# A change to a kernel

A Trainium2 kernel in Tile. Each change is traced through the code before it is run; then its result is given, and at the end why.

## The inputs

From the reference program:

~~~python
D_MODEL = 2048
BATCH = 1
SEQ = 256
DEPTH = 1
DEC_BATCH = 8
DEC_SEQ = 8
PAST_LEN = 1024
PAGE_SIZE = 128
D_MIX = D_MODEL
D_HEAD_ATT = 64
D_ATT = D_MIX // 4
H_ATT = D_ATT // D_HEAD_ATT
Q_BLOCK = 128
D_SSD = D_MIX // 2
P_SSD = 64
H_SSD = D_SSD // P_SSD
G_SSD = 2
E_SSD = H_SSD // G_SSD
N_SSD = 128
SSD_CONV_W = 4
SSD_CONV_DIM = D_SSD + 2 * G_SSD * N_SSD
SSD_CHUNK = 128
C_CONF = D_MIX - D_ATT - D_SSD
CONF_W = 31
D_FF = 128 * ((8 * D_MODEL // 3 + 127) // 128)
FFN_CONV_W = 3
D_IN = 3 * D_ATT + D_SSD + SSD_CONV_DIM + H_SSD + 2 * C_CONF
EPS = 1e-6
kernel_name = "hybrid_stickbreak_ssd_conformer_step"
_first_inputs = setup_inputs
_narrow_inputs = setup_inputs
~~~

The reference program's inputs, by name, type and shape:

~~~text
x_prompt: float32 [1, 256, 2048]
x_sample: float32 [8, 8, 2048]
cache_k: float32 [1, 80, 128, 8, 64]
cache_v: float32 [1, 80, 128, 8, 64]
state_ssm: float32 [1, 8, 16, 64, 128]
state_ssd_conv: float32 [1, 8, 3, 1536]
state_conf_conv: float32 [1, 8, 30, 512]
state_ffn_conv: float32 [1, 8, 2, 5504]
page_table: int32 [8, 8]
norm_mix_g: float32 [1, 2048]
w_in: float32 [1, 2048, 5136]
att_logit_bias: float32 [1, 8]
att_norm_g: float32 [1, 512]
ssd_conv_w: float32 [1, 4, 1536]
ssd_conv_b: float32 [1, 1536]
ssd_dt_bias: float32 [1, 16]
ssd_a_log: float32 [1, 16]
ssd_d: float32 [1, 16]
ssd_norm_g: float32 [1, 1024]
conf_conv_w: float32 [1, 31, 512]
conf_conv_b: float32 [1, 512]
conf_ln_g: float32 [1, 512]
conf_ln_b: float32 [1, 512]
w_out: float32 [1, 2048, 2048]
norm_ffn_g: float32 [1, 2048]
w_up: float32 [1, 2048, 11008]
ffn_conv_w: float32 [1, 3, 5504]
ffn_conv_b: float32 [1, 5504]
w_down: float32 [1, 5504, 2048]
norm_final_g: float32 [2048]
~~~

## The kernel

This version passes the check below. Parts that the changes do not touch are left out, as marked.

~~~python
from contextlib import ExitStack
import numpy as np
import concourse.bass as bass
import concourse.bacc as bacc
import concourse.tile as tile
from concourse import mybir
from concourse.bass_utils import run_bass_kernel_spmd
F32 = mybir.dt.float32
F32R = mybir.dt.float32r
I32 = mybir.dt.int32
U32 = mybir.dt.uint32
AF = mybir.ActivationFunctionType
ALU = mybir.AluOpType
PSUM = bass.MemoryType.PSUM
P = 128
NT = 320
NS = 64
DM = 2048
KC = 16
FC = 43
EPS = 1e-6
NEG = -32768.0
RSQ0 = float(0x5F3759DF)
PAGES = 8
POOL = 80
RAWB, HIB, KVB = 4, 3, 2
GRP = [3, 8, 8, 8, 8, 8]
TT = [(0, 64), (64, 128), (192, 128)]
COLS = [("gffn", 16), ("gfin", 16), ("gatt", 4), ("sw", 48), ("sb", 12), ("sd", 8),
        ("gssd", 8), ("cw", 124), ("cb", 4), ("clg", 4), ("clb", 4), ("fw", 129), ("fb", 43),
        ("abias", 8), ("arow", 1), ("dtb", 16), ("alog", 16)]
COFF = {}
_o = 0
# ... lines 34 to 36 left out
NCOL = _o
def body(ctx, tc, a):
    nc = tc.nc
    V, S, T, G, D = nc.vector, nc.scalar, nc.tensor, nc.gpsimd, nc.sync
    def pool(name, bufs=1, space=None):
        if space is None:
            return ctx.enter_context(tc.tile_pool(name=name, bufs=bufs))
        return ctx.enter_context(tc.tile_pool(name=name, bufs=bufs, space=space))
    cp = pool("cp")
    wp = pool("wp")
    big = pool("big")
    rot = pool("rot")
    psm = pool("psm", 2, PSUM)
    psx = pool("psx", 4, PSUM)
    ones = cp.tile([P, P], F32, name="ones")
    nc.vector.memset(ones, 1.0)
    uid = [0]
    def nm(s):
        uid[0] += 1
        return f"{s}{uid[0]}"
    def mm(out, lhsT, rhs, start=False, stop=False):
        T.matmul(out, lhsT, rhs, start=start, stop=stop, skip_group_check=True)
    def tt(e, out, x, y, op):
        e.tensor_tensor(out=out, in0=x, in1=y, op=op)
    def stt(e, out, x, s, y, op0, op1):
        if e is G:
            assert op0 == ALU.mult and s == 1.0
            return tt(e, out, x, y, op1)
        e.scalar_tensor_tensor(out=out, in0=x, scalar=s, in1=y, op0=op0, op1=op1)
    def ts(e, out, x, s1, op0, s2=None, op1=None):
        if op1 is None:
            e.tensor_scalar(out, x, s1, None, op0=op0)
        else:
            e.tensor_scalar(out, x, s1, s2, op0=op0, op1=op1)
    def act(out, x, f, bias=0.0, scale=1.0):
        S.activation(out, x, f, bias=bias, scale=scale)
    def f32(x):
        return x.bitcast(F32)
    with tc.high_priority():
        warm = psx.tile([P, 512], F32, tag="mx", name="warm")
        for i in range(9):
            mm(warm[:, 0:P], ones, ones, start=True, stop=True)
    def t10(name, dt=F32):
        return big.tile([P, 8, NT], dt, tag="T10", name=name, bufs=8)
    x0 = [t10("x0a"), t10("x0b")]
    gm = cp.tile([P, KC], F32, name="gm")
    with tc.high_priority():
        D.dma_start(out=gm, in_=a["gm"])
    def xload(c, n):
        with tc.high_priority():
            D.dma_start(out=x0[c // 8][:, c % 8:c % 8 + n, :], in_=a["x"][:, c:c + n, :])
    with tc.high_priority():
        act(cp.tile([P, 1], F32, name="t0"), ones[:, 0:1], AF.Copy)
        raw0, lo0, hi0 = (wp.tile([P, 1024], F32 if n == "raw" else F32R, tag=n, name=nm(n), bufs=RAWB if n == "raw" else HIB)
                          for n in ("raw", "lo", "hi"))
        cut0 = [slice(0, 256), slice(256, 1024)]
        D.dma_start(out=raw0[:, cut0[0]], in_=a["w_in"][0, 0][:, cut0[0]])
        tc.keep_in_program_order(D.dma_start(out=x0[0][:, 0:1, :], in_=a["x"][:, 0:1, :]))
        tc.keep_in_program_order(D.dma_start(out=raw0[:, cut0[1]], in_=a["w_in"][0, 0][:, cut0[1]]))
        tc.keep_in_program_order(D.dma_start(out=x0[0][:, 1:2, :], in_=a["x"][:, 1:2, :]))
    cols = cp.tile([P, NCOL], F32, name="cols")
    def col(n, i=0, w=1):
        o = COFF[n][0]
        return cols[:, o + i:o + i + w]
    def wgran(src, nk, e=V):
        with tc.high_priority():
            raw = wp.tile([P, 1024], F32, tag="raw", name=nm("raw"), bufs=RAWB)
            lo = wp.tile([P, 1024], F32R, tag="lo", name=nm("lo"), bufs=HIB)
            hi = wp.tile([P, 1024], F32R, tag="hi", name=nm("hi"), bufs=HIB)
            n = nk * P
            D.dma_start(out=raw[:, :n], in_=src)
            act(hi[:, :n], raw[:, :n], AF.Copy)
            tt(e, lo[:, :n], raw[:, :n], f32(hi[:, :n]), ALU.subtract)
        return hi, lo, nk
    gens, done = [], []
    def spawn(g):
        gens.append(g)
        return g
    now = [0]
    def tick():
        now[0] += 1
        for g in list(gens):
            try:
                next(g)
            except StopIteration:
                gens.remove(g)
    def drain(*gs):
        while any(g in gens for g in gs):
            tick()
    def part(ps, gran, xh, xl, first, last):
        hi, lo, nk = gran
        for k in range(nk):
            h = hi[:, k * P:(k + 1) * P]
            l = lo[:, k * P:(k + 1) * P]
            mm(ps, h, xh[:, k, :], start=(first and k == 0))
            mm(ps, h, xl[:, k, :])
            mm(ps, l, xh[:, k, :], stop=(last and k == nk - 1))
            if k in (3, 7):
                tick()
    def mains(ps, parts):
        for i, (g, xh, xl) in enumerate(parts):
            part(ps, g, xh, xl, i == 0, i == len(parts) - 1)
    def pmain():
        return psm.tile([P, NT], F32, tag="mm", name=nm("mm"))
    def pmix(n=512):
        return psx.tile([P, n], F32, tag="mx", name=nm("mx"))
    def pav():
        return psx.tile([P, 512], F32, tag="av", name=nm("av"), bufs=2)
    def t320(n="t"):
        return rot.tile([P, NT], F32, tag="t320", name=nm(n), bufs=4)
    def rsq(ps, n, d, tag, wide=None):
# ... lines 148 to 150 left out
        else:
            v = rot.tile([P, n], F32, tag="rs_v" + tag, name=nm("v"))
            ri = rot.tile([P, n], I32, tag="rs_r" + tag, name=nm("r"))
            q = rot.tile([P, n], F32, tag="rs_q" + tag, name=nm("q"))
            r = ri.bitcast(F32)
        ts(V, v, ps, 1.0 / d, ALU.mult, EPS, ALU.add)
        V.tensor_scalar(ri, v.bitcast(I32), 1, None, op0=ALU.arith_shift_right)
        ts(V, ri, ri, -1.0, ALU.mult, RSQ0, ALU.add)
        for _ in range(3):
            tt(V, q, r, r, ALU.mult)
            stt(V, q, q, -0.5, v, ALU.mult, ALU.mult)
            stt(V, r, q, 1.5, r, ALU.add, ALU.mult)
        return r
    TS3 = [0, 64, 192]
    def tok_sum(ps, sq, start, stop):
        for i, t0 in enumerate(TS3):
            mm(ps[:, i:i + 1], sq[:, t0:t0 + P], one1, start=(start and i == 0), stop=stop)
    def tok_bcast(ps, r):
        for i, (t0, n) in enumerate(TT):
            mm(ps[:, t0:t0 + n], r[:, i:i + 1].to_broadcast([P, P]), ident[:, :n], start=(i == 0), stop=(i == 2))
    def c2(t, c):
        return t[c // 8][:, c % 8]
    def rms_sum(acc, n=1):
        ps = pmix()
        tok_sum(ps, acc, True, True)
        return rsq(ps[:, 0:3], 3, DM * n, "1")
    def rms_rows(r):
        pb = pmix()
        tok_bcast(pb, r)
        rb = rot.tile([P, NT], F32, tag="rb1", name=nm("rb"))
        V.tensor_copy(rb, pb[:, :NT])
        return rb
    xh = [t10("xha", F32R), t10("xhb", F32R)]
    xl = [t10("xla", F32R), t10("xlb", F32R)]
    def xsplit(c, n):
        with tc.high_priority():
            for c in range(c, c + n):
                act(c2(xh, c), c2(x0, c), AF.Copy, scale=gm[:, c:c + 1])
                stt(V, c2(xl, c), c2(x0, c), gm[:, c:c + 1], f32(c2(xh, c)), ALU.mult, ALU.subtract)
    first = []
    with tc.high_priority():
        act(hi0[:, cut0[0]], raw0[:, cut0[0]], AF.Copy)
        act(c2(xh, 0), c2(x0, 0), AF.Copy, scale=gm[:, 0:1])
        tt(V, lo0[:, cut0[0]], raw0[:, cut0[0]], f32(hi0[:, cut0[0]]), ALU.subtract)
        stt(V, c2(xl, 0), c2(x0, 0), gm[:, 0:1], f32(c2(xh, 0)), ALU.mult, ALU.subtract)
        act(c2(xh, 1), c2(x0, 1), AF.Copy, scale=gm[:, 1:2])
        act(hi0[:, cut0[1]], raw0[:, cut0[1]], AF.Copy)
        stt(V, c2(xl, 1), c2(x0, 1), gm[:, 1:2], f32(c2(xh, 1)), ALU.mult, ALU.subtract)
        tt(V, lo0[:, cut0[1]], raw0[:, cut0[1]], f32(hi0[:, cut0[1]]), ALU.subtract)
    first.append((hi0, lo0, 8))
    def wfirst(g):
        first.append(wgran(a["w_in"][g // 2, g % 2], 8))
    xload(2, 2)
    wfirst(1)
    xsplit(2, 2)
    wfirst(2)
    xload(4, 2)
    xsplit(4, 2)
    xload(6, 2)
    xsplit(6, 2)
    wfirst(3)
    xload(8, 4)
    xload(12, 4)
    sqt = [t10("sqa"), t10("sqb")]
    for c in range(8):
        act(c2(sqt, c), c2(x0, c), AF.Square)
    it_i = cp.tile([P, P], I32, tag="scr", name="it_i", bufs=1)
    G.iota(it_i, [[1, P]], base=0, channel_multiplier=0)
    itf = cp.tile([P, P], F32, name="itf")
    G.tensor_copy(itf, it_i)
    ip_i = cp.tile([P, 1], I32, name="ip_i")
    G.iota(ip_i, [[0, 1]], base=0, channel_multiplier=1)
    ipf = cp.tile([P, 1], F32, name="ipf")
    G.tensor_copy(ipf, ip_i)
    ident = cp.tile([P, P], F32, name="ident")
    ts(G, ident, itf, ipf, ALU.is_equal)
    identr = cp.tile([P, P], F32R, name="identr")
    ts(G, identr, itf, ipf, ALU.is_equal)
    triU = cp.tile([P, P], F32, name="triU")
    ts(G, triU, itf, ipf, ALU.is_ge)
    triS = cp.tile([P, P], F32, name="triS")
    ts(G, triS, itf, ipf, ALU.is_lt)
    mkP = cp.tile([P, P], F32R, name="mkP")
    ts(G, mkP, itf, ipf, ALU.is_ge, NEG, ALU.mult)
    mkD = cp.tile([P, P], F32R, name="mkD")
    ts(G, mkD, itf, ipf, ALU.is_lt, NEG, ALU.mult)
    one1 = ones[:, 0:1]
    zero1 = cp.tile([P, 1], F32, name="zero1")
    V.memset(zero1, 0.0)
    blk2 = cp.tile([P, 32], F32, name="blk2")
# ... lines 241 to 243 left out
    seqi = cp.tile([P, 1], I32, name="seqi")
    V.tensor_scalar(seqi, ip_i, 63, 3, op0=ALU.bitwise_and, op1=ALU.arith_shift_right)
    seqf = cp.tile([P, 1], F32, name="seqf")
    G.tensor_copy(seqf, seqi)
    smask2 = cp.tile([P, 8], F32, name="smask2")
    ts(G, smask2, itf[:, :8], seqf, ALU.is_equal)
    smask = smask2[:NS]
    same = cp.tile([NS, 8, 8], F32, name="same")
    G.tensor_copy(same, smask.unsqueeze(2).to_broadcast([NS, 8, 8]))
    samef = same.rearrange("p a b -> p (a b)")
    triU8 = cp.tile([NS, NS], F32, name="triU8")
    tt(G, triU8, triU[:NS, :NS], samef, ALU.mult)
    triS8 = cp.tile([NS, NS], F32, name="triS8")
    tt(G, triS8, triS[:NS, :NS], samef, ALU.mult)
    mk8 = cp.tile([P, NS], F32R, name="mk8")
    ts(G, mk8, itf[:, :NS], 0.0, ALU.mult)
    ts(G, mk8[:NS], triU8, 1.0, ALU.subtract, -NEG, ALU.mult)
    qi = cp.tile([P, 1], I32, name="qi")
    V.tensor_scalar(qi, ip_i, 7, None, op0=ALU.bitwise_and)
    qf = cp.tile([P, 1], F32, name="qf")
    G.tensor_copy(qf, qi)
    mkS = cp.tile([P, 8], F32, name="mkS")
    ts(G, mkS, itf[:, 0:8], qf, ALU.is_ge, NEG, ALU.mult)
    mod32 = cp.tile([P, 1], I32, name="mod32")
    V.tensor_scalar(mod32, ip_i, 31, None, op0=ALU.bitwise_and)
    modf = cp.tile([P, 1], F32, name="modf")
    G.tensor_copy(modf, mod32)
    sel16 = cp.tile([P, 16], F32, name="sel16")
    ts(G, sel16, itf[:, 0:16], modf, ALU.is_equal)
    onesr = cp.tile([P, P], F32R, name="onesr")
    half = cp.tile([P, P], F32R, name="half")
    hm2 = cp.tile([P, 8], F32, name="hm2")
    par_i = cp.tile([P, 2], I32, name="par_i")
    parf = cp.tile([P, 2], F32, name="parf")
    def g_ssdconst():
        ts(G, onesr, itf, 0.0, ALU.mult, 1.0, ALU.add)
        V.tensor_scalar(par_i[:, 0:1], ip_i, 1, None, op0=ALU.bitwise_and)
        V.tensor_scalar(par_i[:, 1:2], ip_i, 31, 1, op0=ALU.bitwise_and, op1=ALU.arith_shift_right)
        G.tensor_copy(parf, par_i)
        yield
        ts(G, half, itf, 64.0, ALU.is_ge, parf[:, 0:1], ALU.is_equal)
        ts(G, hm2, itf[:, :8], parf[:, 1:2], ALU.is_equal)
    blkT = cp.tile([P, 512], F32, name="blkT")
    def g_blkT():
        hd_i = blkT.bitcast(I32)
        G.iota(hd_i.rearrange("p (a b d) -> p a b d", a=4, b=2), [[32, 4], [1, 2], [0, 64]], base=0, channel_multiplier=0)
        yield
        V.tensor_copy(blkT, hd_i)
        ts(V, blkT, blkT, ipf, ALU.is_equal)
    wdt = cp.tile([P, KC, 32], F32, tag="scr", name="wdt", bufs=1)
    D.dma_start(out=wdt, in_=a["w_dt"])
    D.dma_start(out=cols, in_=a["cols"])
    tt(G, wdt, wdt, gm.unsqueeze(2).to_broadcast([P, KC, 32]), ALU.mult)
    pt = cp.tile([1, 64], I32, name="pt")
    D.dma_start(out=pt, in_=a["pt"])
    sst = cp.tile([P, 12, 8, 3], F32, name="sst")
    D.dma_start(out=sst, in_=a["sst"])
    sso = cp.tile([P, 12, 27], F32, name="sso")
    pq = pmix()
    def g_dtmm():
        yield
        for k in range(KC):
            q, j = k // 4, k % 4
            mm(pq[32 * j:32 * j + 32, :NT], wdt[:, k], c2(x0, k), start=(q == 0), stop=(q == 3))
    def s8(v):
        return v.rearrange("p (s t) -> p s t", s=8)
    def win(b):
        g0, g1 = [wgran(a["w_in"][b, kh], 8) for kh in range(2)]
        ps = pmain()
        mains(ps, [(g0, xh[0], xl[0]), (g1, xh[1], xl[1])])
        return ps
    def split(hi, lo, ch, src):
        act(hi[:, ch], src, AF.Copy)
        tt(V, lo[:, ch], src, f32(hi[:, ch]), ALU.subtract)
    def small(n, w=48):
        return rot.tile([P, w], F32, name=n)
# ... lines 320 to 322 left out
    acsr = rot.tile([P, NT], F32R, name="acsr")
    def g_dt():
# ... lines 325 to 332 left out
        for i in range(3):
            stt(V, dx[:, 16 * i:16 * i + 16], pdt[:, 16 * i:16 * i + 16], rt[:, i:i + 1], col("dtb", 0, 16), ALU.mult, ALU.add)
        act(de, dx, AF.Abs)
        act(de, de, AF.Exp, scale=-1.0)
        ts(V, dp, de, 2.0, ALU.add)
        V.reciprocal(dp, dp)
# ... lines 339 to 341 left out
        for k in (15, 13, 11, 9, 7, 5, 3):
            stt(V, dp, dp, 1.0 / k, ds2, ALU.add, ALU.mult)
        stt(V, dp, dp, 1.0, de, ALU.add, ALU.mult)
        ts(V, dx, dx, 0.0, ALU.max)
        stt(V, dt_, dp, 2.0, dx, ALU.mult, ALU.add)
        act(ea[:, 0:16], col("alog", 0, 16), AF.Exp)
        for i in range(3):
            o = slice(16 * i, 16 * i + 16)
            stt(V, da[:, o], dt_[:, o], -1.0, ea[:, 0:16], ALU.mult, ALU.mult)
        dax = t320("dax")[:, 0:144]
        V.memset(dax, 0.0)
# ... lines 353 to 355 left out
        am = cp.tile([NS, 8, 16], F32, tag="scr", name="am", bufs=1)
        V.tensor_copy(am, smask.unsqueeze(2).to_broadcast([NS, 8, 16]))
        tt(V, am, am, da[:NS, 0:16].unsqueeze(1).to_broadcast([NS, 8, 16]), ALU.mult)
        for _ in range(3):
            yield
# ... lines 361 to 377 left out
        for i, (t0, n) in enumerate(TT):
            mm(ps[:48, t0:t0 + n], d3[:n, i], triU8 if i == 0 else triU, start=(i == 0), stop=(i == 2))
        yield
        ah = rot.tile([P, NT], F32R, tag="t320", name="ah", bufs=4)[:48]
        act(ah, ps[:48, :NT], AF.Copy)
        ts(G, acsr, itf[:, 0:1].to_broadcast([P, NT]), 0.0, ALU.mult)
        act(acsr[:32], ps[:32, :NT], AF.Copy)
        tt(V, acsr[32:48], ps[32:48, :NT], f32(ah[32:]), ALU.subtract)
    actx = ExitStack()
    ap = actx.enter_context(tc.tile_pool(name="ap", bufs=1))
    mixF = t10("mixF")
    qT, kT = mixF[:, 0:4], mixF[:, 4:8]
    att = qT
    qpad = ap.tile([P, 4, 8, 32], F32, name="qpad")
    vtok = ap.tile([P, 3, 512], F32, name="vtok")
    wTm = ap.tile([P, 8, P], F32, name="wTm")
    G.memset(wTm[NS:], 0.0)
    ws = [ap.tile([P, NS], F32, name=f"ws{i}") for i in range(2)]
    arow = col("arow")
    nrow = ap.tile([P, 1], F32, name="nrow")
    ts(V, nrow, arow, -1.0, ALU.mult)
    nab = ap.tile([P, 8], F32, name="nab")
    ts(V, nab, col("abias", 0, 8), -1.0, ALU.mult)
    selfp = ap.tile([P, 8, 9], F32, name="selfp")
    V.memset(selfp, 1.0)
    car = ap.tile([P, 4], F32, name="car")
    cpair = ap.tile([P, 4], F32, name="cpair")
    rsel = ap.tile([P, 2], F32, name="rsel")
    ts(G, rsel[:, 1:2], modf, 16.0, ALU.is_ge)
    ts(G, rsel[:, 0:1], modf, 16.0, ALU.is_lt)
    def t384(tag):
        return ap.tile([P, 384], F32, tag=tag, name=nm(tag), bufs={"m": 5, "w": 3}[tag])
    def g_v(c, vch):
        yield
        D.dma_start(out=a["o_v"][:, c], in_=vch)
        pt3 = pmix()
        for i, t0 in enumerate(TS3):
            T.transpose(pt3[:, i * P:(i + 1) * P], vch[:, t0:t0 + P], ident)
        yield
        S.copy(vtok[:, :, c * P:(c + 1) * P], pt3[:, 0:3 * P].rearrange("p (i d) -> p i d", i=3))
    def keep(z, n, nb):
        m = t384("m")[:, 0:n]
        act(m, z, AF.Sigmoid, bias=nb, scale=-1.0)
        return m
    def take(z, n, b):
        w = t384("w")[:, 0:n]
        act(w, z, AF.Sigmoid, bias=b)
        return w
    def later(cum, m, n, init):
        V.tensor_tensor_scan(out=cum[:, ::-1], data0=m[:, ::-1], data1=zero1.to_broadcast([P, n]), initial=init,
                             op0=ALU.mult, op1=ALU.add)
    gv, g_s = [], []
    def g_self():
# ... lines 431 to 436 left out
        zm, mm_ = ws
        tt(V, s8(zm), s8(zs), mkS.unsqueeze(1).to_broadcast([P, 8, 8]), ALU.add)
        act(mm_, zm, AF.Sigmoid, bias=nrow, scale=-1.0)
        act(zm, zm, AF.Sigmoid, bias=arow)
        yield
        for s in range(8):
            later(selfp[:, s, 0:8], mm_[:, 8 * s:8 * s + 8], 8, 1.0)
        sv = selfp.rearrange("p (r e) k -> p r e k", e=2)
        tt(V, cpair, sv[:, :, 0, 0], rsel[:, 0:1].to_broadcast([P, 4]), ALU.mult)
        stt(V, cpair, sv[:, :, 1, 0], rsel[:, 1:2], cpair, ALU.mult, ALU.add)
        done.append("self")
        tt(V, s8(zm), s8(zm), selfp[:, :, 1:9], ALU.mult)
# ... lines 449 to 452 left out
        yield
        tt(V, wTm[:NS], tp[:NS, 0:P].unsqueeze(1).to_broadcast([NS, 8, P]), smask.unsqueeze(2).to_broadcast([NS, 8, P]), ALU.mult)
    pos = {}
    def pages(pr, hf, after=None):
        pu = pt[0:1].rearrange("p (s g) -> p s g", s=8)[:, 2 * pr:2 * pr + 2, 2 * hf:2 * hf + 2]
        if after is not None:
            q = ap.tile([1, 2, 2], I32, tag="pu", name=nm("pu"), bufs=2)
            V.scalar_tensor_tensor(out=q, in0=after[0:1, 0:4].bitcast(I32).rearrange("p (s g) -> p s g", s=2), scalar=0, in1=pu,
                                   op0=ALU.bitwise_and, op1=ALU.bitwise_or)
            pu = q
        with tc.high_priority(offset=10 ** 7):
            return [D.value_load(pu[0:1, e, j:j + 1], min_val=0, max_val=POOL - 1) for e in range(2) for j in range(2)]
    def load(regs):
        t = ap.tile([P, 4, 1024], F32, tag="kv", name=nm("kv"), bufs=KVB)
        with tc.high_priority(offset=10 ** 7):
            for j, r in enumerate(regs):
                D.dma_start(out=t[:, j], in_=a["ckv"][bass.ds(r, 1)].rearrange("a p n -> (a p) n"))
        return t
    def worker(prs, t0, lag, cyc):
        units = [(pr, hf) for pr in prs for hf in (3, 2, 1, 0)]
        kv = load(pages(*units[0]))
        def until(t):
            while now[0] < t:
                yield
        for n, (pr, hf) in enumerate(units):
# ... lines 478 to 480 left out
            po = [pos[gr][:, (2 * (pr % 2) + e) * P:(2 * (pr % 2) + e + 1) * P] for e in range(2)]
            yield from until(t0 + cyc * n if n else t0 - 5)
            z = pmix()[:, 0:256]
            for e in range(2):
                for c in range(4):
                    mm(z[32 * c:32 * c + 32, :], qpad[:, c, 2 * pr + e], kv[:, 2 * e:2 * e + 2, c * P:(c + 1) * P], start=(e == 0), stop=(e == 1))
            yield
            m = keep(z, 256, nrow)
            w = take(z, 256, arow)
            if n + 1 < len(units):
                regs = pages(*units[n + 1], m)
# ... lines 492 to 495 left out
            cum = ap.tile([P, 386], F32, tag="cum", name=nm("cum"), bufs=2)
# ... lines 497 to 509 left out
            for e in range(2):
                for j in range(2):
                    for c in range(4):
                        mm(po[e][32 * c:32 * c + 32, :], wT[:, j * P + 32 * c:j * P + 32 * c + 32], kv[:, 2 * e + j, 512 + c * P:512 + (c + 1) * P],
                           start=(hf == 3 and e == 0 and j == 0 and pr % 2 == 0), stop=(hf == 0 and j == 1))
            if n + 1 < len(units):
                kv = load(regs)
            if hf == 1:
                assert len(gv) == 4 and not any(g in gens for g in gv + g_s)
                for e in range(2):
                    for c in range(4):
# ... lines 521 to 541 left out
    def g_prompt(c):
# ... lines 543 to 549 left out
        for z in zz:
            mm(z[:, P:n], identr, mkP.unsqueeze(1).to_broadcast([P, 2, P]), stop=True)
        yield
        mw = []
        for i, z in enumerate(zz):
            h = 2 * c + i
            mw.append((keep(z[:, 0:n], n, nab[:, h:h + 1]), take(z[:, 0:n], n, col("abias", h))))
        yield
        for m, w in mw:
            cum = ap.tile([P, 386], F32, tag="cum", name=nm("cum"), bufs=2)
# ... lines 560 to 589 left out
    def g_prompts():
        for c in range(4):
            yield from g_prompt(c)
        done.append("prompts")
    def g_attnorm():
        b = slice(0, NS)
        asq = t320("asq")[:, 0:256].rearrange("p (c t) -> p c t", c=4)
        act(asq, att[:, :, b], AF.Square)
        for _ in range(2):
            yield
# ... lines 600 to 609 left out
        for c in range(4):
            stt(V, att[:, c, b], att[:, c, b], col("gatt", c), pb[:, NS * c:NS * c + NS], ALU.mult, ALU.mult)
    def g_attnorm_p():
        while "prompts" not in done:
# ... lines 614 to 618 left out
        for c in range(4):
            act(sq[c], att[:, c, b], AF.Square)
        for _ in range(4):
            yield
# ... lines 623 to 629 left out
        V.tensor_scalar(ri, v.bitcast(I32), 1, None, op0=ALU.arith_shift_right)
        ts(V, ri, ri, -1.0, ALU.mult, RSQ0, ALU.add)
        for _ in range(3):
            for _ in range(2):
                yield
            tt(V, q, r, r, ALU.mult)
            stt(V, q, q, -0.5, v, ALU.mult, ALU.mult)
            stt(V, r, q, 1.5, r, ALU.add, ALU.mult)
        for _ in range(5):
            yield
        for c in range(4):
            pb = pmix()
            mm(pb[:, :256], blkT[:, c * P:(c + 1) * P], r, start=True, stop=True)
            for _ in range(2):
                yield
            stt(V, att[:, c, b], att[:, c, b], col("gatt", c), pb[:, :256], ALU.mult, ALU.mult)
        done.append("attp")
    def g_att():
        g_s.append(spawn(g_self()))
        gp = spawn(g_prompts())
        spawn(g_attnorm_p())
        wk = [spawn(worker([0, 2], 35, 7, 13)), spawn(worker([1, 3], 42, 6, 13))]
        while gp in gens or any(w in gens for w in wk) or any(g in gens for g in gf):
            yield
        while "attp" not in done:
            yield
        done.append("att")
        yield from g_attnorm()
    kps = [pmain(), pmain(), pav()[:, :NT], pav()[:, :NT]]
    G.memset(qpad, 0.0)
    psq = pmix()
    def g_sqmm():
        for h in range(2):
            for _ in range(5 if h == 0 else 2):
                yield
            for k in range(8 * h, 8 * h + 8):
                q, j = k // 4, k % 4
                mm(psq[32 * j:32 * j + 32, :NT], ones[:, 0:32], c2(sqt, k), start=(q == 0), stop=(q == 3))
    for i, (k0, n) in enumerate(((0, 2), (2, 2), (4, 4), (8, 4), (12, 4))):
        if k0 == 8:
            for c in range(8, KC):
                act(c2(sqt, c), c2(x0, c), AF.Square)
            spawn(g_sqmm())
        for b in range(4):
            m = 8 // n
            if k0 == 4 and b == 2:
                xsplit(8, 4)
            if k0 == 8 and b == 0:
                xsplit(12, 4)
            g = i if n == 2 else 2 * i - 2 + b // 2
            if g >= len(first):
                wfirst(g)
            if n == 4 and b == 0:
                wfirst(g + 1) if g + 1 >= len(first) else None
            if k0 == 12 and b == 2:
                spawn(g_dtmm())
            hi, lo, _ = first[g]
            o = slice(b % m * n * P, (b % m + 1) * n * P)
            part(kps[b], (hi[:, o], lo[:, o], n), xh[k0 // 8][:, k0 % 8:k0 % 8 + n], xl[k0 // 8][:, k0 % 8:k0 % 8 + n], k0 == 0, k0 == 12)
            if k0 == 2:
                tick()
    def early(b, mid=None):
        ps = pmix()[:, :NT]
        part(ps, wgran(a["w_in"][b, 0], 8), xh[0], xl[0], True, False)
        r = mid() if mid else None
        part(ps, wgran(a["w_in"][b, 1], 8), xh[1], xl[1], False, True)
        kps.append(ps)
        return r
    def x_sum():
        s = t320("sqs")
        V.tensor_copy(s, psq[:, :NT])
        return rms_sum(s, 32)
    rt = early(4, x_sum)
    rb = early(5, lambda: rms_rows(rt))
    for c in range(4):
        with tc.high_priority():
            stt(V, qT[:, c], kps[c], 0.125, rb, ALU.mult, ALU.mult)
        for h in range(2):
            r = slice(64 * h, 64 * h + 64)
# ... lines 709 to 711 left out
    for c in range(4):
        ps = kps[4 + c] if c < 2 else win(4 + c)
        with tc.high_priority():
            tt(V, kT[:, c], ps, rb, ALU.mult)
        D.dma_start(out=a["o_k"][:, c], in_=kT[:, c])
# ... lines 717 to 724 left out
    D.dma_start(out=cs_, in_=a["cst"])
    uready, mixA = [], []
    def g_conv():
        for c in range(4):
# ... lines 729 to 731 left out
            uh = rot.tile([P, 40, 38], F32, tag="uh", name=nm("uh"), bufs=1)
# ... lines 733 to 735 left out
            D.dma_start(out=a["o_cs"][:, c], in_=cs_[:, c])
            src = up[:, c, 0:38]
            win_ = bass.AP(tensor=src.tensor, offset=src.offset, ap=[list(src.ap[0]), [8, 32], [1, 38]])
            S.copy(uh[:, 8:40], win_)
            acc = ca[:, c].rearrange("p (g t) -> p g t", t=8)
            yield
            for k in range(31):
                wk = col("cw", c * 31 + k)
                uk = uh[:, :, k:k + 8]
                if k == 0:
                    act(acc, uk, AF.Identity, bias=col("cb", c), scale=wk)
                else:
                    stt(V, acc, uk, wk, acc, ALU.mult, ALU.add)
                if k % 3 != 2:
                    yield
    def g_confnorm(cg):
# ... lines 752 to 763 left out
        for c in range(4):
            stt(V, ca[:, c], pb[:, :NT], -1.0 / 512, ca[:, c], ALU.mult, ALU.add)
            act(sg[:, c], ca[:, c], AF.Square)
            if c == 1:
                tt(V, s2, sg[:, 0], sg[:, 1], ALU.add)
# ... lines 769 to 782 left out
        for c in range(4):
            tt(V, ca[:, c], ca[:, c], pb[:, :NT], ALU.mult)
            act(sg[:, c], ca[:, c], AF.Sigmoid, bias=col("clb", c), scale=col("clg", c))
            ts(V, ca[:, c], ca[:, c], col("clg", c), ALU.mult, col("clb", c), ALU.add)
            tt(G, mixF[:, 4 + c], ca[:, c], sg[:, c], ALU.mult)
            yield
# ... lines 789 to 791 left out
        for c in range(4, 8):
            act(mixA[0][:, c], mixF[:, c], AF.Copy)
            yield
    def glu(c):
        ps = win(28 + c)
        with tc.high_priority():
            tt(V, sg[:, c], ps, rb, ALU.mult)
        act(sg[:, c], sg[:, c], AF.Sigmoid)
        ps = win(24 + c)
        u1 = t320("u1")
        with tc.high_priority():
            tt(V, u1, ps, rb, ALU.mult)
        tt(V, up[:, c, 30:286], u1[:, NS:], sg[:, c, NS:], ALU.mult)
        tt(V, us[:, c], s8(u1[:, :NS]), s8(sg[:, c, :NS]), ALU.mult)
        uready.append(c)
# ... lines 807 to 822 left out
    bc4 = rot.tile([P, 4, NT], F32, name="bc4")
    def xs(j):
        return xs8[:, j] if j < 8 else bc4[:, j - 8]
    pres = [rot.tile([P, 40, 11], F32, name=f"pre{i}") for i in range(2)]
    for pr in pres:
        G.memset(pr[:, 8, 0:3], 0.0)
    def g_xbc(j, pre):
# ... lines 830 to 834 left out
        for k in range(4):
            wk = col("sw", j * 4 + k)
            if k == 0:
                act(av, pre[:, :, 0:8], AF.Identity, bias=col("sb", j), scale=wk)
            else:
                stt(V, av, pre[:, :, k:k + 8], wk, av, ALU.mult, ALU.add)
        for _ in range(2):
            yield
# ... lines 843 to 847 left out
    def xbc(j, n):
        pre = pres[n % 2]
        G.tensor_copy(pre[:, 0:8, 0:3], sst[:, j])
        ps = win(12 + n)
        with tc.high_priority():
            tt(V, pre[:, :, 3:11], ps.rearrange("p (g t) -> p g t", t=8), rb.rearrange("p (g t) -> p g t", t=8), ALU.mult)
        xg_.append(spawn(g_xbc(j, pre)))
# ... lines 855 to 858 left out
    def g_ssd():
        while "att" not in done or gdt in gens or any(g in gens for g in xg_):
            yield
        D.dma_start(out=a["o_sc"], in_=sso)
        actx.close()
        xb = rot.tile([P, 40, 38], F32, tag="uh", name="xb", bufs=1).rearrange("p a b -> p (a b)")
# ... lines 865 to 869 left out
        sp_ = sctx.enter_context(tc.tile_pool(name="sp", bufs=1))
        Y = sp_.tile([P, 8, NT], F32, name="Y")
        spx["Y"] = Y
        btok = sp_.tile([P, 2, 256], F32, name="btok")
        cbm = [sp_.tile([NS, 2, NS], F32, name="cbm0"), sp_.tile([P, 2, P], F32, name="cbm1"), sp_.tile([P, 2, P], F32, name="cbm2")]
        def rows(t0, n, m, k, e=G):
            R = sp_.tile([P, 512], F32R, tag="R", name=nm("R"), bufs=2)
            tt(e, R.rearrange("p (h l) -> p h l", h=k), acsr[:, t0:t0 + n].bitcast(F32).unsqueeze(1).to_broadcast([P, k, n]),
               m.unsqueeze(2).to_broadcast([P, k, n]), ALU.mult)
            return R
        for g in range(2):
# ... lines 881 to 895 left out
        def heads(v):
            return v.rearrange("p (h d) -> p h d", h=8)
        def over64(v, n):
            return v.unsqueeze(2).to_broadcast([n, 8, 64])
        def tokmajor(i, g):
            t0, n = TT[i]
            f = sp_.tile([P, 512], F32, tag="xf", name=f"xf{i}_{g}", bufs=6)
            if i:
                d = sp_.tile([P, 512], F32, tag="xd", name=f"xd{i}_{g}", bufs=3)
# ... lines 905 to 911 left out
            if i == 0:
                d = xS[g]
                tt(V, heads(d[:n]), heads(p4[:n]), over64(fac[:n, 8 * g:8 * g + 8], n), ALU.mult)
                D.dma_start(out=d[NS:], in_=d[:NS])
            else:
                tt(G, heads(d[:n]), heads(f[:n]), over64(dec[:n, h8], n), ALU.mult)
            xf[i, g], xd[i, g] = f, d
        def prompt_state(g):
            yield from tokmajor(1, g)
            yield from tokmajor(2, g)
            yield
            S0[g] = sp_.tile([P, 512], F32, tag="S0", name=f"S0_{g}", bufs=2)
            ps = pmix()
            mm(ps, btok[:, 0, g * P:(g + 1) * P], xd[1, g], start=True, stop=True)
            for _ in range(2):
                yield
            S.copy(S0[g], ps)
            spawn(last_state(g))
        def last_state(g):
            so = sp_.tile([P, 512], F32, tag="xd", name=nm("so"), bufs=3)
            tt(G, heads(so), heads(S0[g]), over64(etp[:, 8 * g:8 * g + 8], P), ALU.mult)
            ps = pmix()
            mm(ps, btok[:, 1, g * P:(g + 1) * P], xd[2, g], start=True, stop=True)
            yield
            tt(V, so, so, ps, ALU.add)
            for _ in range(2):
                yield
            D.dma_start(out=a["o_sp"][:, 512 * g:512 * g + 512], in_=so)
            done.append(f"o{g}")
        def quad(qd):
            g = qd // 2
            py = pav()
            for i in (1, 2):
                t0, n = TT[i]
                R = rows(t0, n, sel16[:, 4 * qd:4 * qd + 4], 4)
# ... lines 947 to 951 left out
                if i == 2:
                    ce = sp_.tile([P, 4, P], F32, tag="E", name=nm("ce"), bufs=4)
                    act(ce, pr, AF.Exp)
                    tt(G, ce, ce, xs(10 + g)[:, t0:t0 + n].unsqueeze(1).to_broadcast([P, 4, P]), ALU.mult)
                mm(pr, identr, mkD.unsqueeze(1).to_broadcast([P, 4, P]), stop=True)
                E = sp_.tile([P, 4, P], F32, tag="E", name=nm("E"), bufs=4)
                for h in range(4):
                    hh = 16 * i + 4 * qd + h
                    act(E[:, h], pr[:, h * P:(h + 1) * P], AF.Exp, bias=nacs[:, hh:hh + 1])
                tt(V, E, E, cbm[i][:, g].unsqueeze(1).to_broadcast([P, 4, P]), ALU.mult)
                for _ in range(3):
                    yield
                for h in range(4):
# ... lines 965 to 967 left out
                    hp = slice(hl * 64, hl * 64 + 64)
                    mm(o, xf[i, g][:, hp], E[:, h], start=(i == 1 and h < 2), stop=(i == 1))
                if i == 2:
                    for h in range(4):
# ... lines 972 to 976 left out
            for c in range(2):
                j = 2 * qd + c
                stt(V, Y[:, j, NS:], xs(j)[:, NS:], col("sd", j), py[:, 256 * c:256 * c + 256], ALU.mult, ALU.add)
        ee = sp_.tile([P, 512], F32, name="ee")
        ey = sp_.tile([P, 512], F32, name="ey")
        def states(g, b):
            hs = []
            for jj in range(4):
                h0 = sp_.tile([P, 512], F32, tag="h0", name=nm("h0"), bufs=4)
                with tc.high_priority():
                    D.dma_start(out=h0, in_=a["h0"][g, 4 * b + jj])
                hs.append(h0)
            return hs
        def sample_group(g):
            hs = states(g, 0)
            yield from tokmajor(0, g)
            R = rows(0, NS, sel16[:, 8 * g:8 * g + 8], 8)
# ... lines 994 to 996 left out
            mm(pr, onesr, R, start=True)
            mm(pr, identr, mk8.unsqueeze(1).to_broadcast([P, 8, NS]), stop=True)
            yield
            E = sp_.tile([P, 4, P], F32, tag="E", name=nm("E"), bufs=4)
            Ev = E.rearrange("p a b -> p (a b)")
            for h in range(8):
                act(Ev[:NS, h * NS:(h + 1) * NS], pr[:NS, h * NS:(h + 1) * NS], AF.Exp, bias=nacs[:NS, 8 * g + h:8 * g + h + 1])
            E8 = Ev[:NS].rearrange("p (h l) -> p h l", h=8)
            tt(V, E8, E8, cbm[0][:, g].unsqueeze(1).to_broadcast([NS, 8, NS]), ALU.mult)
            for _ in range(2):
                yield
# ... lines 1008 to 1014 left out
            for b in range(2):
# ... lines 1016 to 1022 left out
                yo = sp_.tile([P, 4, P], F32, tag="E", name=nm("yo"), bufs=4).rearrange("p a b -> p (a b)")
# ... lines 1024 to 1032 left out
            for c in range(4):
                j = 4 * g + c
                stt(V, Y[:, j, :NS], xs(j)[:, :NS], col("sd", j), ey[:, j * NS:(j + 1) * NS], ALU.mult, ALU.add)
        R = rows(0, NS, hm2, 8, V)
        for _ in range(2):
# ... lines 1038 to 1042 left out
        def w1(g):
            for _ in range(10 * g):
                yield
            yield from prompt_state(g)
            yield from quad(2 * g)
            yield from quad(2 * g + 1)
            done.append(f"q{g}")
        def w2():
            for g in range(2):
                yield from sample_group(g)
                done.append(f"s{g}")
# ... lines 1054 to 1059 left out
    def zfin(j, ps):
        with tc.high_priority():
            tt(V, sz[:, j], ps, rb, ALU.mult)
# ... lines 1063 to 1066 left out
    for j in (6, 7):
        part(pz[j - 6], wgran(a["w_in"][32 + j, 0], 8), xh[0], xl[0], True, False)
    mixAh, mixAl = mixA[0], t10("mixAl", F32R)
    for c in range(4):
        act(mixAh[:, c], mixF[:, c], AF.Copy)
    for c in range(8):
        tt(V, mixAl[:, c], mixF[:, c], f32(mixAh[:, c]), ALU.subtract)
    for j in (6, 7):
        part(pz[j - 6], wgran(a["w_in"][32 + j, 1], 8), xh[1], xl[1], False, True)
        zfin(j, pz[j - 6])
    def g_silu():
        for j in range(8):
            sgz = t320("sgz")
            act(sgz, sz[:, j], AF.Sigmoid)
            tt(G, sz[:, j], sz[:, j], sgz, ALU.mult)
            yield
# ... lines 1083 to 1085 left out
    def g_ynorm(g):
        while f"q{g}" not in done or f"s{g}" not in done or gz in gens:
            yield
        Y = spx["Y"]
        mixY[g] = t10(f"mixY{g}", F32R)
        sa = t320("sa")
        for c in range(4):
            j = 4 * g + c
            tt(V, Y[:, j], Y[:, j], sz[:, j], ALU.mult)
            act(sz[:, j], Y[:, j], AF.Square)
            if c == 1:
                tt(V, sa, sz[:, j - 1], sz[:, j], ALU.add)
# ... lines 1098 to 1110 left out
        for c in range(4):
            j = 4 * g + c
            stt(V, sz[:, j], Y[:, j], col("gssd", j), pb[:, :NT], ALU.mult, ALU.mult)
            split(mixY[g][:, 0:4], mixY[g][:, 4:8], c, sz[:, j])
    gy = [spawn(g_ynorm(g)) for g in range(2)]
    for oc in range(KC):
        xr = t320("xr")
        with tc.high_priority():
# ... lines 1119 to 1122 left out
        with tc.high_priority():
            tt(V, c2(x2, oc), xr, ps, ALU.add)
    drain(gy[0])
    for oc in range(KC):
        g0 = wgran(a["w_out"][oc, 1][:, 0:512], 4)
        ps = pmain()
        mains(ps, [(g0, mixY[0][:, 0:4], mixY[0][:, 4:8])])
        with tc.high_priority():
            tt(V, c2(x2, oc), c2(x2, oc), ps, ALU.add)
    drain(gy[1], gs_)
    spx["ctx"].close()
    fctx = ExitStack()
    fp = fctx.enter_context(tc.tile_pool(name="fp", bufs=1))
    h2h = [fp.tile([P, 8, NT], F32R, name=f"h2h{i}") for i in range(2)]
    h2l = [t10("h2la", F32R), t10("h2lb", F32R)]
    acc2 = t320("acc2")
    fst = fp.tile([P, FC, 8, 2], F32, name="fst")
    for oc in range(KC):
        if oc == 6:
            tc.keep_in_program_order(D.dma_start(out=fst, in_=a["fst"]))
        g0 = wgran(a["w_out"][oc, 1][:, 512:1024], 4)
        ps = pmain()
        mains(ps, [(g0, mixY[1][:, 0:4], mixY[1][:, 4:8])])
        xo = c2(x2, oc)
        with tc.high_priority():
            tt(V, xo, xo, ps, ALU.add)
            act(c2(h2h, oc), xo, AF.Copy, scale=col("gffn", oc))
            stt(V, c2(h2l, oc), xo, col("gffn", oc), f32(c2(h2h, oc)), ALU.mult, ALU.subtract)
        sq = t320("sq")
        act(sq, xo, AF.Square)
        if oc == 0:
            G.tensor_copy(acc2, sq)
        else:
            tt(V if oc == KC - 1 else G, acc2, sq, acc2, ALU.add)
    rbs = []
    fso = fp.tile([P, FC, 18], F32, name="fso")
    gpre = [fp.tile([P, 338], F32, name=f"gpre{i}") for i in range(3)]
    for pr in gpre:
        G.memset(pr[:, 80:82], 0.0)
    def upm(b, mid=None):
        grans = [wgran(a["w_up"][b, kh], 8) for kh in range(2)]
        ps = pmain()
        part(ps, grans[0], h2h[0], h2l[0], True, False)
        if mid:
            mid()
        part(ps, grans[1], h2h[1], h2l[1], False, True)
        return ps
    pre1 = []
    def upc(f, ab, i):
# ... lines 1172 to 1184 left out
        ac = fp.tile([P, NT], F32, tag="fac", name=nm("fac"), bufs=3)
        av = s8(ac[:, :NS])
        for k in range(3):
            wk = col("fw", f * 3 + k)
            if k == 0:
                act(ac[:, NS:], pre[:, 80:336], AF.Identity, bias=col("fb", f), scale=wk)
                act(av, pv[:, :, 0:8], AF.Identity, bias=col("fb", f), scale=wk)
            else:
                stt(V, ac[:, NS:], pre[:, 80 + k:336 + k], wk, ac[:, NS:], ALU.mult, ALU.add)
                stt(V, av, pv[:, :, k:k + 8], wk, av, ALU.mult, ALU.add)
        act(ac, ac, AF.Silu)
        tt(G, ac, ac, rb2, ALU.mult)
        ps = pre1.pop() if pre1 else upm(FC + f)
        av_ = fp.tile([P, NT], F32, tag="fav", name=nm("fav"), bufs=2)
        with tc.high_priority():
# ... lines 1200 to 1204 left out
    def g_state():
        for g in range(2):
            for k in range(2):
                ss = [2 * k, 4 + 2 * k, 2 * k + 1, 5 + 2 * k]
                bm = fp.tile([P, P], F32, tag="bm", name=nm("bm"), bufs=2)
                hs = []
                for i, s in enumerate(ss):
                    r = slice(32 * i, 32 * i + 32)
                    ts(G, bm[r], spx["bS"][r, g], smask2[r, s:s + 1], ALU.mult)
                    h0 = fp.tile([P, 512], F32, tag="h0", name=nm("h0"), bufs=6)
# ... lines 1215 to 1266 left out
    D.dma_start(out=a["o_fc"], in_=fso)
# ... lines 1268 to 1289 left out
        D.dma_start(out=a["o_y"][:, c:c + n], in_=xx)
    fctx.close()
OUTS = [("o_y", (P, KC, NT)), ("o_k", (P, 4, NT)), ("o_v", (P, 4, NT)), ("o_sp", (P, 1024)), ("o_ss", (2, 8, P, 512)),
        ("o_sc", (P, 12, 27)), ("o_cp", (P, 4, 30)), ("o_cs", (P, 4, 8, 30)), ("o_fc", (P, FC, 18))]
def chan(v):
    v = np.asarray(v)
    n = v.shape[-1] // P
    return np.moveaxis(v.reshape(v.shape[:-1] + (n, P)), -1, 0)
def blocks(w, kh):
    k, n = w.shape
    return np.ascontiguousarray(w.reshape(kh, k // kh // P, P, n // P, P).transpose(3, 0, 2, 1, 4)).reshape(n // P, kh, P, -1)
def kernel(**inputs):
    i = {k: np.asarray(v) for k, v in inputs.items()}
    A = {}
# ... lines 1304 to 1327 left out
    def cw(v):
        return chan(v).transpose(0, 2, 1).reshape(P, -1)
    def row(v):
        return np.broadcast_to(v.reshape(1, -1), (P, v.size))
# ... lines 1332 to 1340 left out
    A = {k: np.ascontiguousarray(v) for k, v in A.items()}
    nc = bacc.Bacc("TRN2", target_bir_lowering=False, num_devices=1, dynamic_dma_scratch_size=1024)
    aps = {}
    for n, v in A.items():
        aps[n] = nc.dram_tensor("in_" + n, v.shape, mybir.dt.from_np(v.dtype), kind="ExternalInput").ap()
    for n, s in OUTS:
        aps[n] = nc.dram_tensor(n, s, F32, kind="ExternalOutput").ap()
# ... lines 1348 to 1351 left out
    def toks(o, n):
        t = np.asarray(o).transpose(2, 1, 0).reshape(NT, n)
        return np.ascontiguousarray(t[NS:]), np.ascontiguousarray(t[:NS])
# ... lines 1355 to 1357 left out
    def rows(o):
        o = np.asarray(o)
        return np.ascontiguousarray(np.moveaxis(o, 0, -1))
# ... lines 1361 to 1376 left out
~~~

## The check

Each version is built for the chip and then run in the instruction-level simulator with its race detector on. The run must end, and the outputs must be finite and agree with the reference within bounds. A version can fail by a data race, a semaphore race, a deadlock, NaN or inf, wrong values, a read of memory that it has not written, or a refusal by the build. The simulator fills memory that was never written with NaN and refuses most reads of bytes that still belong to an earlier tile. Tile gives a tile its slot at its first write; tiles of one tag take their slots in the order in which the code first writes them, while other ready work may be reordered; a deadlock over slots is found when the kernel is built.

## Change 1, to the kernel above

~~~diff
--- before.py
+++ after.py
@@ -57,19 +57,19 @@
     def mm(out, lhsT, rhs, start=False, stop=False):
         T.matmul(out, lhsT, rhs, start=start, stop=stop, skip_group_check=True)
     def tt(e, out, x, y, op):
-        e.tensor_tensor(out=out, in0=x, in1=y, op=op)
+        return e.tensor_tensor(out=out, in0=x, in1=y, op=op)
     def stt(e, out, x, s, y, op0, op1):
         if e is G:
             assert op0 == ALU.mult and s == 1.0
             return tt(e, out, x, y, op1)
-        e.scalar_tensor_tensor(out=out, in0=x, scalar=s, in1=y, op0=op0, op1=op1)
+        return e.scalar_tensor_tensor(out=out, in0=x, scalar=s, in1=y, op0=op0, op1=op1)
     def ts(e, out, x, s1, op0, s2=None, op1=None):
         if op1 is None:
             e.tensor_scalar(out, x, s1, None, op0=op0)
         else:
             e.tensor_scalar(out, x, s1, s2, op0=op0, op1=op1)
     def act(out, x, f, bias=0.0, scale=1.0):
-        S.activation(out, x, f, bias=bias, scale=scale)
+        return S.activation(out, x, f, bias=bias, scale=scale)
     def f32(x):
         return x.bitcast(F32)
     with tc.high_priority():
@@ -82,15 +82,18 @@
     gm = cp.tile([P, KC], F32, name="gm")
     with tc.high_priority():
         D.dma_start(out=gm, in_=a["gm"])
+    head = [True]
+    def pin(i):
+        return tc.keep_in_program_order(i) if head[0] else i
     def xload(c, n):
         with tc.high_priority():
-            D.dma_start(out=x0[c // 8][:, c % 8:c % 8 + n, :], in_=a["x"][:, c:c + n, :])
+            pin(D.dma_start(out=x0[c // 8][:, c % 8:c % 8 + n, :], in_=a["x"][:, c:c + n, :]))
     with tc.high_priority():
         act(cp.tile([P, 1], F32, name="t0"), ones[:, 0:1], AF.Copy)
         raw0, lo0, hi0 = (wp.tile([P, 1024], F32 if n == "raw" else F32R, tag=n, name=nm(n), bufs=RAWB if n == "raw" else HIB)
                           for n in ("raw", "lo", "hi"))
         cut0 = [slice(0, 256), slice(256, 1024)]
-        D.dma_start(out=raw0[:, cut0[0]], in_=a["w_in"][0, 0][:, cut0[0]])
+        pin(D.dma_start(out=raw0[:, cut0[0]], in_=a["w_in"][0, 0][:, cut0[0]]))
         tc.keep_in_program_order(D.dma_start(out=x0[0][:, 0:1, :], in_=a["x"][:, 0:1, :]))
         tc.keep_in_program_order(D.dma_start(out=raw0[:, cut0[1]], in_=a["w_in"][0, 0][:, cut0[1]]))
         tc.keep_in_program_order(D.dma_start(out=x0[0][:, 1:2, :], in_=a["x"][:, 1:2, :]))
@@ -104,9 +107,9 @@
             lo = wp.tile([P, 1024], F32R, tag="lo", name=nm("lo"), bufs=HIB)
             hi = wp.tile([P, 1024], F32R, tag="hi", name=nm("hi"), bufs=HIB)
             n = nk * P
-            D.dma_start(out=raw[:, :n], in_=src)
-            act(hi[:, :n], raw[:, :n], AF.Copy)
-            tt(e, lo[:, :n], raw[:, :n], f32(hi[:, :n]), ALU.subtract)
+            pin(D.dma_start(out=raw[:, :n], in_=src))
+            pin(act(hi[:, :n], raw[:, :n], AF.Copy))
+            pin(tt(e, lo[:, :n], raw[:, :n], f32(hi[:, :n]), ALU.subtract))
         return hi, lo, nk
     gens, done = [], []
     def spawn(g):
@@ -185,18 +188,18 @@
     def xsplit(c, n):
         with tc.high_priority():
             for c in range(c, c + n):
-                act(c2(xh, c), c2(x0, c), AF.Copy, scale=gm[:, c:c + 1])
-                stt(V, c2(xl, c), c2(x0, c), gm[:, c:c + 1], f32(c2(xh, c)), ALU.mult, ALU.subtract)
+                pin(act(c2(xh, c), c2(x0, c), AF.Copy, scale=gm[:, c:c + 1]))
+                pin(stt(V, c2(xl, c), c2(x0, c), gm[:, c:c + 1], f32(c2(xh, c)), ALU.mult, ALU.subtract))
     first = []
     with tc.high_priority():
-        act(hi0[:, cut0[0]], raw0[:, cut0[0]], AF.Copy)
-        act(c2(xh, 0), c2(x0, 0), AF.Copy, scale=gm[:, 0:1])
-        tt(V, lo0[:, cut0[0]], raw0[:, cut0[0]], f32(hi0[:, cut0[0]]), ALU.subtract)
-        stt(V, c2(xl, 0), c2(x0, 0), gm[:, 0:1], f32(c2(xh, 0)), ALU.mult, ALU.subtract)
-        act(c2(xh, 1), c2(x0, 1), AF.Copy, scale=gm[:, 1:2])
-        act(hi0[:, cut0[1]], raw0[:, cut0[1]], AF.Copy)
-        stt(V, c2(xl, 1), c2(x0, 1), gm[:, 1:2], f32(c2(xh, 1)), ALU.mult, ALU.subtract)
-        tt(V, lo0[:, cut0[1]], raw0[:, cut0[1]], f32(hi0[:, cut0[1]]), ALU.subtract)
+        pin(act(hi0[:, cut0[0]], raw0[:, cut0[0]], AF.Copy))
+        pin(act(c2(xh, 0), c2(x0, 0), AF.Copy, scale=gm[:, 0:1]))
+        pin(tt(V, lo0[:, cut0[0]], raw0[:, cut0[0]], f32(hi0[:, cut0[0]]), ALU.subtract))
+        pin(stt(V, c2(xl, 0), c2(x0, 0), gm[:, 0:1], f32(c2(xh, 0)), ALU.mult, ALU.subtract))
+        pin(act(c2(xh, 1), c2(x0, 1), AF.Copy, scale=gm[:, 1:2]))
+        pin(act(hi0[:, cut0[1]], raw0[:, cut0[1]], AF.Copy))
+        pin(stt(V, c2(xl, 1), c2(x0, 1), gm[:, 1:2], f32(c2(xh, 1)), ALU.mult, ALU.subtract))
+        pin(tt(V, lo0[:, cut0[1]], raw0[:, cut0[1]], f32(hi0[:, cut0[1]]), ALU.subtract))
     first.append((hi0, lo0, 8))
     def wfirst(g):
         first.append(wgran(a["w_in"][g // 2, g % 2], 8))
@@ -291,13 +294,8 @@
         V.tensor_copy(blkT, hd_i)
         ts(V, blkT, blkT, ipf, ALU.is_equal)
     wdt = cp.tile([P, KC, 32], F32, tag="scr", name="wdt", bufs=1)
-    D.dma_start(out=wdt, in_=a["w_dt"])
-    D.dma_start(out=cols, in_=a["cols"])
-    tt(G, wdt, wdt, gm.unsqueeze(2).to_broadcast([P, KC, 32]), ALU.mult)
     pt = cp.tile([1, 64], I32, name="pt")
-    D.dma_start(out=pt, in_=a["pt"])
     sst = cp.tile([P, 12, 8, 3], F32, name="sst")
-    D.dma_start(out=sst, in_=a["sst"])
     sso = cp.tile([P, 12, 27], F32, name="sso")
     pq = pmix()
     def g_dtmm():
@@ -670,6 +668,10 @@
             for c in range(8, KC):
                 act(c2(sqt, c), c2(x0, c), AF.Square)
             spawn(g_sqmm())
+        if k0 == 8:
+            for t_, n_ in ((wdt, "w_dt"), (cols, "cols"), (pt, "pt"), (sst, "sst")):
+                pin(D.dma_start(out=t_, in_=a[n_]))
+            tt(G, wdt, wdt, gm.unsqueeze(2).to_broadcast([P, KC, 32]), ALU.mult)
         for b in range(4):
             m = 8 // n
             if k0 == 4 and b == 2:
@@ -688,6 +690,7 @@
             part(kps[b], (hi[:, o], lo[:, o], n), xh[k0 // 8][:, k0 % 8:k0 % 8 + n], xl[k0 // 8][:, k0 % 8:k0 % 8 + n], k0 == 0, k0 == 12)
             if k0 == 2:
                 tick()
+    head[0] = False
     def early(b, mid=None):
         ps = pmix()[:, :NT]
         part(ps, wgran(a["w_in"][b, 0], 8), xh[0], xl[0], True, False)
~~~

### Trace

1. The diff, hunk by hunk.
- Helpers: `tt`, `stt` and `act` now return their instruction; operands are unchanged.
- New `head = [True]` and `pin(i)`, which calls `tc.keep_in_program_order(i)` while `head[0]` holds. `xload` DMAs into `x0` (tag "T10") go through it.
- The first `raw0` DMA is pinned (tag "raw").
- `wgran`: the DMA, the ScalarE copy into `hi` and the subtract into `lo` are pinned (tags "raw" 4 slots, "hi" and "lo" 3 slots).
- `xsplit` and the eight head instructions are pinned (`xh`, `xl`, `hi0`, `lo0`).
- Constant block: the DMAs into `wdt`, `cols`, `pt`, `sst` and the GpSimd multiply of `wdt` by `gm` are removed.
- Main loop: those DMAs return in the same order under `if k0 == 8:`, pinned, followed by the multiply.
- `head[0] = False` stands after the loop.

2. Returned values. Is any caller disturbed by a helper that returns an instruction? `stt` for GpSimd already did `return tt(...)`, and the other callers use these as statements. `pin` either returns its argument or makes a call whose kind the passing code already makes: `tc.keep_in_program_order(D.dma_start(...))`. The new use on ScalarE and VectorE instructions passes the same sort of object. Every `pin` call comes after `def pin` in program order, since `wgran` and `xsplit` are defined and called later. This closes.

3. Can pinning close a cycle over slots? Run "hi"/"lo" with 3 slots. Granule 0 (`hi0`) takes slot 0, `wfirst(1)` slot 1, `wfirst(2)` slot 2, and `wfirst(3)` must wait for granule 0's release. Granule 0's readers are the `k0 == 0` matmuls with n=2, m=4: they need `hi0`, `lo0`, and `xh`/`xl` chunks 0 and 1. Those are written by the eight head instructions, which come first in the ScalarE and VectorE pinned orders. So granule 0 is released without needing anything pinned after `wfirst(3)`.

4. Middle trip: i=2, k0=4, `g = 2*2 - 2 + b//2`, giving 2, 2, 3, 3. At b=2 `xsplit(8, 4)` stands in the code after granule 3's split; it needs `xload(8, 4)`, which is pinned on the sync queue after `wfirst(3)`'s DMA. That DMA uses the fourth "raw" slot and waits for no slot. At i=3, k0=8, `xsplit(12, 4)` comes first, then `wfirst(4)` with g=4 and `wfirst(5)`. Granule 4 needs granule 1's hi/lo slot, read last at k0=2; granule 5 needs granule 2's, read last at k0=4, b=1. Its "raw" slot is granule 1's, read by that granule's own split. Last trip: i=4, k0=12, g=6 and 7; `wfirst(6)` needs granule 3's slot, read last at k0=4, b=3, and `wfirst(7)` needs granule 4's, read last at k0=8, b=1. All these wait on earlier work. No cycle appears in the printed lines.

5. The moved DMAs in the pinned sync order: `wdt` has tag "scr" with one slot, shared with `it_i` and later `am`. The DMA must wait for `it_i`'s last reader, `G.tensor_copy(itf, it_i)`, which depends only on the iota. `am` is first written in `g_dt`, whose matmul input comes from `g_dtmm`; the spawn of `g_dt` is left out, so that order rests on its name `gdt` and is not needed further here. The DMA into `wdt` can issue.

6. Readers of `wdt`. `g_dtmm` reads `wdt[:, k]`; it is spawned at `k0 == 12 and b == 2`. The DMA and the multiply are traced at k0=8, so write precedes read. The multiply reads `gm`, loaded at the top. `wdt` closes.

7. Readers of `pt` and `sst`. `pages` reads `pt[0:1]` inside `worker`, started from `g_att`, which needs `qpad` from the query projections after the loop. `xbc` copies `sst[:, j]` after `rb` exists, also after the loop. Both come after k0=8.

8. Readers of `cols`, through `col(n, i, w)`, which returns `cols[:, o + i:o + i + w]`. Most calls sit in generators: `g_conv`, `g_xbc`, `g_dt`, `g_prompt`. Which body-level statements execute before the loop? Between `g_dt` and `kps` stand, at the indentation of `body`:
`arow = col("arow")`
`ts(V, nrow, arow, -1.0, ALU.mult)`
`ts(V, nab, col("abias", 0, 8), -1.0, ALU.mult)`
These are not inside any `def`: they follow `actx = ExitStack()` and precede `def t384`. They emit VectorE instructions immediately.

9. Does anything write `cols` before them under the new order? `cols = cp.tile([P, NCOL], F32, name="cols")` only declares it. The one printed write before was `D.dma_start(out=cols, in_=a["cols"])` in the constant block, above these statements; the diff deletes it. The new write is in the loop `for i, (k0, n) in enumerate(...)`, on the fourth trip, after `kps`, `G.memset(qpad, 0.0)` and `psq`. None of the diff's hunks moves `nrow` or `nab`. The left-out lines 241 to 243 (around `blk2`) and 320 to 322 do not change in the diff, and the original full DMA into `cols` is the printed source for these columns.

10. Could dependency tracking place the late DMA ahead of the early read? Dependencies are taken in program order: the read of `cols` comes first, so the later DMA is a write after a read and must wait for the VectorE instruction, rather than the reverse. Pinning does not turn that edge round. The read of `arow` (one column) and of `abias` (eight columns) therefore touches bytes nobody has written, and a tile that has not yet been given its slot by a first write. `ts` passes `x` straight to `tensor_scalar` with no guard.

11. How it would surface. `nrow` feeds `act(mm_, zm, AF.Sigmoid, bias=nrow, scale=-1.0)` and `keep(z, 256, nrow)`; `nab` feeds the prompt sigmoids. Were the read let through, NaN would follow, but the unwritten read itself comes earlier.

12. The rest. `head[0] = False` precedes `early`, so later granules are unpinned as before. The new GpSimd multiply sits behind the constant operations on GpSimd and has SBUF operands only. No semaphore is written by hand.

13. Weighing: the pinning holds together on the printed lines. The moved load of `cols` leaves `ts(V, nrow, arow, -1.0, ALU.mult)` and the `nab` line reading a tile before its first write, on every schedule. The forecast is a read of memory never written; NaN is a lesser reading of the same fault.

Verdict before the run: it reads memory that it has not written, or goes out of bounds (chance of passing: 3 in 100).

### Result

The version read memory that it had not written, or went out of bounds.

~~~text
RuntimeError: Attempt to read data for sbuf tensor cols_98 (id: 14) accessed memory that's uninitialized
~~~

## Trying a fix

Steps 8 to 10 found it: `cols_98` (id: 14) is the `cols` tile, read uninitialized by the `nrow` and `nab` lines. The repair moves both computations behind the load; moving the load back would undo the change. No other printed read of these four loads precedes them.

~~~diff
--- before.py
+++ after.py
@@ -394,7 +394,5 @@
     arow = col("arow")
     nrow = ap.tile([P, 1], F32, name="nrow")
-    ts(V, nrow, arow, -1.0, ALU.mult)
     nab = ap.tile([P, 8], F32, name="nab")
-    ts(V, nab, col("abias", 0, 8), -1.0, ALU.mult)
     selfp = ap.tile([P, 8, 9], F32, name="selfp")
     V.memset(selfp, 1.0)
@@ -673,4 +671,6 @@
                 pin(D.dma_start(out=t_, in_=a[n_]))
             tt(G, wdt, wdt, gm.unsqueeze(2).to_broadcast([P, KC, 32]), ALU.mult)
+            ts(V, nrow, arow, -1.0, ALU.mult)
+            ts(V, nab, col("abias", 0, 8), -1.0, ALU.mult)
         for b in range(4):
             m = 8 // n
~~~

Both reads now follow the `cols` load in program order, so they wait for it. `arow` remains a mere view, and `nrow` and `nab` keep their tiles; their consumers start after the loop. The two VectorE instructions need no shared slot, so a new cycle is unlikely. The failing version was already built and scheduled. The remaining risk is an early read in a left-out line or a second fault later in the run. Chance of passing: 88 in 100.

The patched version passed the check.

The run confirms that the build and the simulated run accept the two computations behind the load; the patched version was not run on a chip. The fault is cured: all four loads stay late and pinned, and only the two small computations give up their early place. "moving the load back would undo the change" overstates: it would undo one of four moved loads, with the pinning kept. That "their consumers start after the loop" rests on the spawn of `g_att`, which is left out; the passing run shows that no consumer reads `nrow` or `nab` before they are written.

## Why change 1 failed

A tile's bytes must be written before a VectorE instruction reads them, and dependencies follow program order: a load traced after a read waits for that read and cannot supply it. The first rule comes from the check, the order from the code. Before the change, `D.dma_start(out=cols, in_=a["cols"])` in the constant block stood above both computations. A chip would be harmed too (not run): `nrow` and `nab`, biases of the attention sigmoids, would be computed from whatever the bytes held.

The trace in hindsight. The forecast was right. Steps 8 and 9 decided it and hold. Recounted: g is 2, 2, 3, 3 at `k0 == 4`, 4, 4, 5, 5 at 8 and 6, 6, 7, 7 at 12; with three "hi"/"lo" slots granules 4, 5, 6 and 7 reuse those of 1, 2, 3 and 4, as step 4 says. The failing run settles steps 3, 4 and 11: the build ended, so no cycle over slots stood in the way, and the unwritten read was reported before any NaN. It also settles step 2's assumption that pinning takes ScalarE and VectorE instructions. Steps 5 and 7 rested partly on unprinted spawns of `g_dt` and `g_att`; the patched version passed with the other three loads left where the change put them. The need for `qpad` that step 7 names does not hold back the read of `pt`: `worker` runs `kv = load(pages(*units[0]))` before it touches `qpad`, so only the place of the spawn orders that read.

To carry over. When a change moves a load later in program order, list every statement that runs between the old place and the new one and reads the tile, including short body-level constants set up between generator definitions.
